# A change to a kernel

A Trainium2 kernel in raw Bass. Each change is traced through the code before it is run; then its result is given, and at the end why.

## The inputs

From the reference program:

~~~python
D_MODEL = 1024
BATCH = 1
SEQ = 1024
DEPTH = 2
POOL_WINDOWS = (2, 4, 8, 16)
POOL_GROUPS = len(POOL_WINDOWS)
POOL_WIDTH = D_MODEL // 2
POOL_GROUP_DIM = POOL_WIDTH // POOL_GROUPS
DIFF_HEADS = 4
DIFF_WIDTH = D_MODEL - POOL_WIDTH
DIFF_VDIM = DIFF_WIDTH // DIFF_HEADS
DIFF_QKDIM = DIFF_VDIM // 2
AB_IN = POOL_WIDTH + 3 * DIFF_WIDTH
Q_BLOCK = 128
ROPE_THETA = 10000.0
MLSTM_HEADS = 4
MLSTM_V_WIDTH = D_MODEL
MLSTM_VDIM = MLSTM_V_WIDTH // MLSTM_HEADS
MLSTM_QKDIM = MLSTM_VDIM // 2
MLSTM_QK_WIDTH = MLSTM_HEADS * MLSTM_QKDIM
MLSTM_IN = 2 * MLSTM_QK_WIDTH + 2 * MLSTM_V_WIDTH + 2 * MLSTM_HEADS
MLSTM_CONV = 4
MLSTM_CHUNK = 64
D_FF = 2816
FFN_CONV = 3
N_EVEN = (DEPTH + 1) // 2
N_ODD = DEPTH // 2
RMS_EPS = 1e-6
NEG_INF = -1e30
kernel_name = 'hybrid_pool_diffattn_mlstm_convffn'
~~~

The reference program's inputs, by name, type and shape:

~~~text
x: float32 [1, 1024, 1024]
positions: int32 [1, 1024]
ab_norm_g: float32 [1, 1024]
ab_w_in: float32 [1, 1024, 2048]
pool_w: float32 [1, 4, 128, 128]
pool_scale: float32 [1, 512]
q_norm_g: float32 [1, 64]
k_norm_g: float32 [1, 64]
lambda_q1: float32 [1, 64]
lambda_k1: float32 [1, 64]
lambda_q2: float32 [1, 64]
lambda_k2: float32 [1, 64]
subln_g: float32 [1, 128]
ab_w_out: float32 [1, 1024, 1024]
ml_norm_g: float32 [1, 1024]
ml_w_in: float32 [1, 1024, 3080]
ml_conv_w: float32 [1, 4, 1024]
ml_conv_b: float32 [1, 1024]
ml_gate_b: float32 [1, 8]
ml_out_norm_g: float32 [1, 1024]
ml_w_out: float32 [1, 1024, 1024]
ffn_norm_g: float32 [2, 1024]
ffn_w_up: float32 [2, 1024, 5632]
ffn_conv_w: float32 [2, 3, 5632]
ffn_conv_b: float32 [2, 5632]
ffn_w_down: float32 [2, 2816, 1024]
~~~

## The kernel

This version passes the check below. Parts that the changes do not touch are left out, as marked.

~~~python
import math
from contextlib import ExitStack
import concourse.bass as bass
from concourse import mybir
import numpy as np
F32 = mybir.dt.float32
F32R = mybir.dt.float32r
I32 = mybir.dt.int32
ALU = mybir.AluOpType
ACT = mybir.ActivationFunctionType
AX = mybir.AxisListType.X
P = 128
D = 1024
S = 1024
KC = D // P
TB = S // P
HALF = 512
SQ = S // 4
FIRST = 3 * P
HEADS = 4
# ... lines 21 to 24 left out
FC = DFF // P
N_PROD = 7
DOWN_ORDER = (FC - 2, 0, 1, 2, 3, FC - 1)
DOWN_SIZES = (4, 2)
LAST = len(DOWN_SIZES) - 1
PAIR0 = 4
# ... lines 31 to 38 stand in the diff
EPS = 1e-6
NEG = -1e30
LAM_INIT = 0.8 - 0.6 * math.exp(-0.3 * 0)
ROPE_THETA = 10000.0
QSCALE = QKD ** -0.5
MSCALE = P ** -0.5
# ... lines 45 to 72 left out
def program(nc, x_in, pos_in, wall, pool_w, params, lam4, consts, scratch, gated_rows, out):
    with ExitStack() as ctx:
# ... lines 75 to 125 left out
        on = at("o_normed", [P, TB, P], F32, r_res + 4 * K4)
# ... lines 127 to 218 left out
        def half(*key):
# ... lines 220 to 327 left out
        def act_stat(act, ph):
# ... lines 329 to 333 left out
            act.activation(sqt[:, :].rearrange("p (i a) -> p i a", i=TB), src, ACT.Copy).then_inc(stat_act[ph], 1)
            act.wait_ge(stat_pe[ph], 2)
            act.activation(rbc[:, :], dn[:, 0, :], ACT.Copy).then_inc(stat_act[ph], 1)
        def act_stat_factors(act, ph):
# ... lines 338 to 342 left out
            act.activation(sqt[:, :].rearrange("p (i a) -> p i a", i=TB), src, ACT.Copy).then_inc(stat_act[ph], 1)
        def act_stat_rows(act, ph):
            act.wait_ge(stat_pe[ph], 2)
            act.activation(rbc[:, :], dn[:, 0, :], ACT.Copy).then_inc(stat_act[ph], 1)
# ... lines 347 to 352 left out
        def act_norm_high(act, ph, c, X, src, ready, value):
            act.wait_ge(ready, value)
            act.activation(X[0][:, c, :], src, ACT.Copy, scale=pc(PC_NORM + ph * KC + c)).then_inc(xt_hi[ph], 1)
# ... lines 356 to 365 left out
        def dve_norm(dve, ph, c, X, src):
            dve.wait_ge(xt_hi[ph], c + 1)
            dve.scalar_tensor_tensor(X[1][:, c, :], src, pc(PC_NORM + ph * KC + c), X[0][:, c, :].bitcast(F32),
                                     ALU.mult, ALU.subtract).then_inc(xt_lo[ph], 1)
# ... lines 370 to 456 left out
        def act_copy_stat(act, g, m):
# ... lines 458 to 461 left out
            act.activation(std[:, 16 * m:16 * m + 16], sums, ACT.Copy).then_inc(xt_free, 1)
# ... lines 463 to 472 left out
        def act_wide(act, g):
# ... lines 474 to 479 left out
            act.activation(wide_rows(g)[:, :].rearrange("p (i a) -> p i a", i=16), src, ACT.Copy).then_inc(wide, 1)
# ... lines 481 to 526 left out
        def sp_tables(sp):
# ... lines 528 to 531 left out
            for t, table in ((1, cosT), (0, sinT)):
                packed = scratch[t, :, 0:SQ].rearrange("(s f) j -> f s j", s=4)
                for a in range(4):
                    to = table[32 * a:32 * a + 32, :].rearrange("f (s j) -> f s j", s=4)
                    sp.dma_start(to, packed).then_inc(tab_in, 16)
# ... lines 537 to 645 left out
        def act_OT_half(act, h, t):
            key = ("OT", h, t)
            xt_filled(act, key)
            act.activation(cat0[:, POOL_G + h, t * HALF:(t + 1) * HALF], xt, ACT.Copy, scale=sub8[:, 0:1]).then_inc(xt_free, 1)
# ... lines 650 to 657 left out
        def act_OT_last(act):
            act.wait_ge(ot_pe, 1)
            act.activation(cat0[:, POOL_G + HEADS - 1, :], pj[:, 0, :], ACT.Copy, scale=sub8[:, 0:1]).then_inc(pj_free[0], 1)
        def pool_group(t):
            return POOL_G - 1 - t
        def pe_PW(pe, t):
# ... lines 664 to 667 left out
            for half in range(2):
                o = half_take(pe, ("PW", t, half))
                pe.matmul(o, pwt[:, g * P:(g + 1) * P], prr[:, half * HALF:(half + 1) * HALF], start=True, stop=True).then_inc(pw_done, 1)
        def act_PW(act, t, halves=(0, 1)):
            g = pool_group(t)
            for half in halves:
                act.wait_ge(pw_done, 2 * t + half + 1)
                half_done(act.activation(cat0[:, g, half * HALF:(half + 1) * HALF], bank(("PW", t, half)), ACT.Copy,
                                         scale=pc(PC_POOL + g)), ("PW", t, half))
        def dve_pool(dve, t, part):
# ... lines 678 to 709 left out
            dve.tensor_tensor(prr[:, 0:w - 1], src[:, PAD:PAD + w - 1], pu[:, PAD:PAD + w - 1], ALU.subtract).then_inc(pool_r, 1)
# ... lines 711 to 798 left out
        def act_copyT(act, h, i, g):
# ... lines 800 to 808 left out
            act.activation(wT[:, idx % 2, 0:width], xt[:, 0:width], ACT.Copy).then_inc(xt_free, 1)
        def act_PV(act, h, i):
# ... lines 811 to 816 left out
            act.activation(osb[:, i, :], po, ACT.Copy, scale=rinv[:, r:r + 1]).then_inc(o_copy, 1)
# ... lines 818 to 838 left out
        def act_first_cut(act, n):
            act.wait_ge(first_in[n], 16)
            act.activation(whi[:, n, 0:FIRST], raw[:, n, 0:FIRST], ACT.Copy).then_inc(first_high, 1)
        def dve_first_cut(dve, n):
            dve.wait_ge(first_high, n + 1)
            dve.tensor_tensor(wlo[:, n, 0:FIRST], raw[:, n, 0:FIRST], whi[:, n, 0:FIRST].bitcast(F32),
                              ALU.subtract).then_inc(first_ready, 1)
        def act_rest_cut(act, n, at0=FIRST):
            act.wait_ge(w_in[n], 16)
            act.activation(whi[:, n, at0:D], raw[:, n, at0:D], ACT.Copy).then_inc(w_high, 1)
        def dve_rest_cut(dve, n, at0=FIRST):
            dve.wait_ge(w_high, td(n + 1))
            dve.tensor_tensor(wlo[:, n, at0:D], raw[:, n, at0:D], whi[:, n, at0:D].bitcast(F32),
                              ALU.subtract).then_inc(w_ready, 1)
        def act_mixer0(act):
# ... lines 854 to 866 left out
            def angles():
                act.wait_ge(s_pos, 16)
                act.activation(ang[:, :], posi[:, 0:SQ], ACT.Copy, scale=posi[:, SQ:SQ + 1].bitcast(F32)).then_inc(turn_in, 1)
                act.wait_ge(turn_in, 1)
                act.activation(turni[:, :], ang[:, :], ACT.Copy, scale=1.0 / (2 * math.pi)).then_inc(turn_in, 1)
# ... lines 872 to 1153 left out
        def act_cat(act, l, c, X, src):
            act.activation(X[0][:, c, :], src, ACT.Copy).then_inc(cat_hi[l], 1)
        def dve_cat(dve, l, q, c, X, src):
            dve.wait_ge(cat_hi[l], q + 1)
            dve.tensor_tensor(X[1][:, c, :], src, X[0][:, c, :].bitcast(F32), ALU.subtract).then_inc(cat_lo[l], 1)
# ... lines 1159 to 1183 left out
        def act_out_chunk(act, f, c):
# ... lines 1185 to 1189 left out
            if c % 2 == 0:
                evacuated(act, j)
                act.activation(f.X[0][:, c, 0:HALF], res[:, c, 0:HALF], ACT.Copy, scale=gain(f, c)).then_inc(xt_hi[ph], 1)
                act.wait_ge(t1_made, f.l * KC // 2 + c // 2 + 1)
                act.activation(f.X[0][:, c, HALF:S], f.t1[c // 2], ACT.Copy, scale=gain(f, c)).then_inc(xt_hi[ph], 1)
# ... lines 1195 to 1197 left out
        def act_pair_base(act, f, p):
            if p:
                act.wait_ge(tt_made, f.l * SUMS + 3 * p - 1)
            evacuated(act, jobs[f"out{f.l}", 2 * p])
            act.activation(rbc[:, :], res[:, 2 * p, :], ACT.Copy, scale=gain(f, 2 * p)).then_inc(t_base, 1)
        def act_pair_high(act, f, p):
            act.wait_ge(tt_made, f.l * SUMS + 3 * p + 3)
# ... lines 1205 to 1233 left out
        def dve_out_low(dve, f, c):
            ph = 2 * f.l + 1
            evacuated(dve, jobs[f"out{f.l}", c])
            if c % 2 == 0:
                dve.tensor_tensor(f.t1[c // 2], res[:, c, HALF:S], res[:, c, 0:HALF], ALU.subtract).then_inc(t1_made, 1)
                for half, x in enumerate((res[:, c, 0:HALF], f.t1[c // 2])):
                    dve.wait_ge(t1_made, f.l * KC // 2 + c // 2 + 1)
                    dve.wait_ge(xt_hi[ph], 3 * (c // 2) + half + 1)
                    at0 = half * HALF
                    dve.scalar_tensor_tensor(f.X[1][:, c, at0:at0 + HALF], x, gain(f, c), f.X[0][:, c, at0:at0 + HALF].bitcast(F32),
                                             ALU.mult, ALU.subtract).then_inc(xt_lo[ph], 1)
            else:
# ... lines 1246 to 1249 left out
                dve.scalar_tensor_tensor(f.X[1][:, c, :], res[:, c, :], gain(f, c), f.X[0][:, c, :].bitcast(F32),
                                         ALU.mult, ALU.subtract).then_inc(xt_lo[ph], 1)
        def dve_pair_sums(dve, f, p):
# ... lines 1253 to 1260 left out
            dve.scalar_tensor_tensor(t3, res[:, c, HALF:S], gain(f, c), rbc[:, HALF:S],
                                     ALU.mult, ALU.subtract).then_inc(tt_made, 1)
            dve.wait_ge(tt_made, f.l * SUMS + 3 * p + 1)
            dve.tensor_tensor(t2, t3, rbc[:, 0:HALF], ALU.add).then_inc(tt_made, 1)
            dve.wait_ge(tt_made, f.l * SUMS + 3 * p + 2)
            dve.scalar_tensor_tensor(t4, res[:, c, 0:HALF], gain(f, c), t2,
                                     ALU.mult, ALU.subtract).then_inc(tt_made, 1)
        def dve_pair_low(dve, f, p):
            dve.wait_ge(tt_hi, f.l * KC // 2 + p + 1)
            for at0, src in f.whole[p]:
                to = slice(at0, at0 + src.shape[1])
                ins = dve.tensor_tensor(f.tl[:, p, to], src, f.th[:, p, to].bitcast(F32), ALU.subtract)
# ... lines 1273 to 1290 left out
        t1_made, t_base, tt_made, tt_hi, tt_lo = (sem(x) for x in ("t1_made", "t_base", "tt_made", "tt_hi", "tt_lo"))
        c_high, c_ready, s_made, prod_done = (sem(x) for x in ("c_high", "c_ready", "s_made", "prod_done"))
        p1_copied, parts = sem("p1_copied"), sem("parts")
        center, taps, silu_done, gated = (sem(x) for x in ("center", "taps", "silu_done", "gated"))
        act_hi, act_lo = sem("act_hi"), sem("act_lo")
        a_out, dn_full, down_added = (sem(x) for x in ("a_out", "dn_full", "down_added"))
        STAGES = 4
        a_in = [sem(f"a_in{i}") for i in range(STAGES)]
        SH = 8
        STAGED = [p for p in range(len(DOWN_ORDER)) if DOWN_ORDER[p] < FC - 2]
        FIRST_PRODS = ("a11", "s1", "a12", "s4", "s2", "s3", "a22")
        PRODS = ("a11", "s2", "s3", "s1", "a22", "a12", "s4")
# ... lines 1303 to 1311 left out
        ALL_PARTS = len(FIRST_PARTS) + len(PARTS) * (FC - 1)
        def block_parts(m):
            shared = ("v22", "v21", "v12") if m >= N_BLOCK - 2 else ()
            return ("u1",) * (m >= 2) + ("u2",) + shared + ("e22", "c22", "e21", "a11", "c12")
        def block_part(m, name):
# ... lines 1317 to 1327 stand in the diff
            def __init__(self, l):
                self.l = l
                self.X = (XB, XA)[l]
                self.T0 = (T_FFN0, T_FFN1)[l]
                self.T1 = self.T0 + 2 * FC
# ... lines 1333 to 1348 left out
                self.ab = at(f"ffn_gated{l}", [P, 2, S], F32, r_m1)
                self.a = [self.ab[:, i, :] for i in range(2)]
                hi, lo = (at(f"act_{x}_buf{l}", [P, 4, S], F32R, far + o * K4) for x, o in (("hi", 0), ("lo", 8)))
                late = [at(f"act_last{l}_{i}", [P, S], F32R, r)[:, :] for i, r in enumerate((far + 14 * K4, far + 15 * K4, near + 7 * K4, near + 15 * K4))]
                self.hi = [hi[:, i, :] for i in range(4)] + late[0:4:2]
                self.lo = [lo[:, i, :] for i in range(4)] + late[1:4:2]
                self.stage = at(f"act_stage{l}", [P, 2 * STAGES, S], F32, near)
                self.pair_stage = [at(f"pair_stage{l}_{i}", [P, 7 * HALF], F32, r) for i, r in enumerate((near, far + 4 * K4))]
# ... lines 1357 to 1360 left out
                self.pair = [(halves[2 * i], halves[2 * i + 1]) for i in range(4)]
                self.u = [at(f"down_u{l}_{i}", [P, 2, HALF], F32, r) for i, r in enumerate((r_rbc, r_m1))]
# ... lines 1363 to 1372 left out
            def g_tile(self, j):
                return self.T0 + 2 * j + (j == 0) + DOWN_SIZES[0] * (j >= FC)
            def u_tile(self, j):
                return self.T0 + 2 * j + (j != 0) + DOWN_SIZES[0] * (j >= FC)
# ... lines 1377 to 1412 left out
        def act_cut(act, f, t):
# ... lines 1414 to 1416 left out
            if t < 2 * W_RING:
                act.wait_ge(tile_done, td(f.T0 - W_RING + t // 2 + 1))
            elif first <= t < first + 2 * W_RING:
                act.wait_ge(tile_done, td(f.T1 + DOWN_SIZES[0] - W_RING + (t - first) // 2 + 1))
            else:
                act.wait_ge(prod_done, f.l * N_PROD * N_UP + t - 2 * W_RING + 1)
            if name[0] == "a":
                raw_landed(act, f.g_tile(j) if name == "a22" else f.u_tile(j))
            else:
                act.wait_ge(s_made, f.l * 4 * N_UP + 4 * j + int(name[1]))
            act.activation(f.cut(t, whi), f.source(j, name), ACT.Copy).then_inc(c_high, 1)
        def pool_low(pool, f, j, name):
            t = prod(j, name) - 1
            pool.wait_ge(c_high, f.l * N_PROD * N_UP + t + 1)
            pool.tensor_tensor(f.cut(t, wlo), f.source(j, name), f.cut(t, whi).bitcast(F32), ALU.subtract).then_inc(c_ready, 1)
        def pool_s1(pool, f, j):
            raw_landed(pool, f.g_tile(j))
            if j:
                pool.wait_ge(c_ready, f.l * N_PROD * N_UP + prod(j - 1, "s4"))
# ... lines 1436 to 1438 left out
        def pool_s2(pool, f, j):
            raw_landed(pool, f.u_tile(j))
            pool.wait_ge(s_made, f.l * 4 * N_UP + 4 * j + 1)
            if j:
                pool.wait_ge(c_ready, f.l * N_PROD * N_UP + prod(j - 1, "s2"))
            pool.tensor_tensor(wsum[1][:, :], wsum[0][:, :], f.source(j, "a11"), ALU.subtract).then_inc(s_made, 1)
        def pool_s3(pool, f, j):
            raw_landed(pool, f.g_tile(j))
            raw_landed(pool, f.u_tile(j))
            if j:
                pool.wait_ge(c_ready, f.l * N_PROD * N_UP + prod(j - 1, "s3"))
            pool.tensor_tensor(wsum[2][:, :], f.source(j, "a11"), f.source(j, "a21"), ALU.subtract).then_inc(s_made, 1)
        def pool_s4(pool, f, j):
            pool.wait_ge(s_made, f.l * 4 * N_UP + 4 * j + 3)
            pool.wait_ge(c_ready, f.l * N_PROD * N_UP + prod(j, "s1"))
            pool.tensor_tensor(wsum[0][:, :], f.source(j, "a12"), wsum[1][:, :], ALU.subtract).then_inc(s_made, 1)
        def pe_room(pe, f, j, name):
# ... lines 1456 to 1467 left out
            else:
                pe.wait_ge(parts, l * LAYER_PARTS + part(j - 1, {"a11": "c11", "s1": "c12", "s2": "u2", "s3": "c21"}[name]))
# ... lines 1470 to 1479 left out
        def pe_product(pe, f, j, name):
            t = prod(j, name) - 1
            pe.wait_ge(c_ready, f.l * N_PROD * N_UP + t + 1)
# ... lines 1483 to 1491 left out
            ins.then_inc(prod_done, 1)
# ... lines 1493 to 1498 left out
        def pe_down(pe, f, c, d, inner):
            size, n = DOWN_SIZES[c], chunk_tile(f, c, d)
# ... lines 1501 to 1503 left out
            if inner[0] == 0:
# ... lines 1505 to 1507 left out
                elif e == 1:
                    pe.wait_ge(parts, f.l * LAYER_PARTS + part(FC - 1, "c12"))
                elif e == 2:
                    pe.wait_ge(silu_done, f.l * FC + FC)
                elif e == 3:
                    pe.wait_ge(gated, f.l * FC + FC)
                elif c == LAST and d < 4:
                    pe.wait_ge(parts, f.l * LAYER_PARTS + block_part(N_BLOCK - 1, ("a11", "u2", "e21", "c12")[d]))
                else:
                    pe.wait_ge(down_added, f.l * KC * len(DOWN_SIZES) + e - 3)
            sides = ((0,), (1,)) if f.l and c == LAST and d == KC - 1 else ((0, 1),)
            for side in sides:
                for i in inner:
                    p = chunk_at(c) + i
                    pe.wait_ge(act_lo, f.l * AC + act_at(p) + 1)
                    at0 = P * size * (d % per) + P * i
                    for q, (w, x) in enumerate(((whi, f.hi), (whi, f.lo), (wlo, f.hi))):
# ... lines 1525 to 1529 left out
        def pe_block(pe, f, m, name):
            l, j, c = f.l, FC + m, m // 2
            t = prod(j, name) - 1
            pe.wait_ge(c_ready, l * N_PROD * N_UP + t + 1)
# ... lines 1534 to 1538 left out
            elif name == "a22":
                pe.wait_ge(parts, l * LAYER_PARTS + block_part(m, "e22"))
            elif name == "s4":
                pe.wait_ge(parts, l * LAYER_PARTS + block_part(m, "c22"))
            elif m == 0:
                pe.wait_ge(down_added, l * KC * len(DOWN_SIZES) + KC - 3 + ("a11", "s2", "s3", "s1").index(name))
            else:
                pe.wait_ge(parts, l * LAYER_PARTS + block_part(m - 1, {"a11": "a11", "s2": "u2", "s3": "e21", "s1": "c12"}[name]))
            more = name in ("a12", "a22", "s4")
# ... lines 1548 to 1555 stand in the diff
                                        start=(not more and q == 0 and i == 0), stop=(q == 1 and i == 2), skip_group_check=more)
            ins.then_inc(prod_done, 1)
        def pe_ffn(pe, l):
            f = Ffn_of[l]
            for name in FIRST_PRODS:
                pe_product(pe, f, 0, name)
                if name == "s4":
                    pe_stat(pe, 2 * l + 1, 0)
                if name == "s2":
# ... lines 1565 to 1568 left out
            for i in range(DOWN_SIZES[0]):
                for d in (0, 1):
                    pe_down(pe, f, 0, d, (i,))
            for d in range(2, KC):
                pe_down(pe, f, 0, d, range(DOWN_SIZES[0]))
            for m in range(N_BLOCK):
                for name in PRODS:
                    pe_block(pe, f, m, name)
            for d in range(KC):
                pe_down(pe, f, LAST, d, range(DOWN_SIZES[LAST]))
        def dve_u2(dve, f, j):
            dve.wait_ge(prod_done, f.l * N_PROD * N_UP + prod(j, "s2"))
            dve.wait_ge(p1_copied, f.l * (FC + 2) + j + 1)
            dve.tensor_tensor(f.v[0][:, :], f.B, f.v[0][:, :], ALU.add).then_inc(parts, 1)
        def dve_u3(dve, f, j):
            dve.wait_ge(prod_done, f.l * N_PROD * N_UP + prod(j, "s3"))
            dve.wait_ge(parts, f.l * LAYER_PARTS + part(j, "u2"))
            dve.tensor_tensor(f.v[1][:, :], f.E, f.v[0][:, :], ALU.add).then_inc(parts, 1)
        def dve_c22(dve, f, j):
            dve.wait_ge(prod_done, f.l * N_PROD * N_UP + prod(j, "s1"))
# ... lines 1589 to 1593 left out
        def dve_c21(dve, f, j):
            dve.wait_ge(prod_done, f.l * N_PROD * N_UP + prod(j, "a22"))
# ... lines 1596 to 1602 left out
        def dve_c11(dve, f, j):
            dve.wait_ge(prod_done, f.l * N_PROD * N_UP + prod(j, "a12"))
# ... lines 1605 to 1610 left out
        def dve_c12(dve, f, j):
            dve.wait_ge(prod_done, f.l * N_PROD * N_UP + prod(j, "s4"))
# ... lines 1613 to 1621 left out
            dve.wait_ge(center, f.l * 2 * FC + 2 * j + m + 1)
            dve.wait_ge(parts, f.l * LAYER_PARTS + part(j, ("hg", "hu")[m]))
            dve.scalar_tensor_tensor(y[:, 2:S], h[:, 0:S - 2], f.tap(j, m, 0), y[:, 2:S], ALU.mult, ALU.add).then_inc(taps, 1)
            dve.wait_ge(taps, f.l * 4 * FC + 4 * j + 2 * m + 1)
            dve.scalar_tensor_tensor(y[:, 1:S], h[:, 0:S - 1], f.tap(j, m, 1), y[:, 1:S], ALU.mult, ALU.add).then_inc(taps, 1)
        def dve_gated(dve, f, j):
# ... lines 1628 to 1634 stand in the diff
            b11, b12, b21, b22 = (f.ab[:, i, h * HALF:(h + 1) * HALF] for i in range(2) for h in range(2))
            at0 = f.l * SUMS + 3 * (KC // 2) + 4 * r
            dve.wait_ge(a_out, 16 * (f.l * A_OUT + out_at(PAIR0 + 2 * r + 1)))
            dve.tensor_tensor(b22, b22, b12, ALU.subtract).then_inc(tt_made, 1)
            dve.wait_ge(tt_made, at0 + 1)
            dve.tensor_tensor(b12, b12, b11, ALU.subtract).then_inc(tt_made, 1)
            dve.wait_ge(tt_made, at0 + 2)
# ... lines 1642 to 1654 stand in the diff
            dve.wait_ge(parts, f.l * LAYER_PARTS + block_part(m, name))
        def dve_block_prod(dve, f, m, name):
            dve.wait_ge(prod_done, f.l * N_PROD * N_UP + prod(FC + m, name))
        def dve_block(dve, f, m):
            u = f.u[m % 2][:, :, :]
            if m >= 2:
                dve_block_prod(dve, f, m, "a11")
                dve_block_done(dve, f, m - 2, "u2")
                dve_block_add(dve, f, m, "u1", u, f.block_room("a11"))
            dve_block_prod(dve, f, m, "s2")
# ... lines 1665 to 1667 left out
            else:
                dve.wait_ge(p1_copied, f.l * (FC + 2) + FC + m + 1)
                dve.wait_ge(down_added, f.l * KC * len(DOWN_SIZES) + KC)
            dve_block_add(dve, f, m, "u2", u, f.block_room("s2"))
            if m >= N_BLOCK - 2:
                dve_block_done(dve, f, m, "u2")
                for row, half in ((1, 1), (1, 0), (0, 1)):
                    to = f.res_of(m, row, half)
                    dve.tensor_tensor(to, u, to, ALU.add).then_inc(parts, 1)
# ... lines 1677 to 1694 stand in the diff
            dve.wait_ge(act_hi, f.l * AC + act_at(p) + 1)
            dve.tensor_tensor(f.lo[p], f.gated_source(p), f.hi[p].bitcast(F32), ALU.subtract).then_inc(act_lo, 1)
        def act_p1(act, f, j):
            act.wait_ge(prod_done, f.l * N_PROD * N_UP + prod(j, "a11"))
            if j:
                act.wait_ge(parts, f.l * LAYER_PARTS + part(j - 1, "c12"))
            act.activation(f.v[0][:, :], f.A, ACT.Copy).then_inc(p1_copied, 1)
# ... lines 1702 to 1709 left out
        def act_silu(act, f, j):
            act.wait_ge(taps, f.l * 4 * FC + 4 * j + 2)
            if j:
                act.wait_ge(gated, f.l * FC + j)
            act.activation(f.sg[:, :], f.y[0], ACT.Silu).then_inc(silu_done, 1)
# ... lines 1715 to 1721 stand in the diff
                act.wait_ge(prod_done, f.l * N_PROD * N_UP + prod(FC - 1, "a22"))
            else:
                act.wait_ge(prod_done, f.l * N_PROD * N_UP + N_PROD * (N_UP - 2))
            act.activation(f.hi[p], f.gated_source(p), ACT.Copy).then_inc(act_hi, 1)
        def act_block_u(act, f, m):
# ... lines 1727 to 1757 stand in the diff
            elif n < f.T1 + DOWN_SIZES[0]:
                act.wait_ge(tile_done, td(n - W_RING + 1))
            else:
                act.wait_ge(prod_done, f.l * N_PROD * N_UP + N_PROD * N_UP - 4 + 2 * (n - f.T1 - DOWN_SIZES[0] - 2 * N_BLOCK))
            raw_landed(act, n)
            act.activation(whi[:, n % W_RING, :], raw[:, n % RAW_RING, :], ACT.Copy).then_inc(w_high, 1)
        def pool_down_low(pool, n):
            pool.wait_ge(w_high, td(n + 1))
            pool.tensor_tensor(wlo[:, n % W_RING, :], raw[:, n % RAW_RING, :], whi[:, n % W_RING, :].bitcast(F32),
                               ALU.subtract).then_inc(w_ready, 1)
        def dve_down(dve, f, c, d):
            n, e = chunk_tile(f, c, d), KC * c + d
            parts_of = 2 if f.l and c == LAST and d == KC - 1 else 1
            for t in range(parts_of):
# ... lines 1772 to 1777 left out
                half = slice(t * S // parts_of, (t + 1) * S // parts_of)
                dve.tensor_tensor(res[:, d, half], f.room(e)[:, half], res[:, d, half], ALU.add).then_inc(down_added, 1)
        def down_final(f, d):
            return down_added, f.l * KC * len(DOWN_SIZES) + KC * LAST + d + 1
        def dve_ffn(dve, l):
# ... lines 1783 to 1793 left out
            dve_u2(dve, f, 1)
            dve_u3(dve, f, 1)
            dve_taps(dve, f, 0, 1)
            dve_gated(dve, f, 0)
            for j in range(1, FC - 1):
# ... lines 1799 to 1804 stand in the diff
                dve_c11(dve, f, j)
                dve_taps(dve, f, j, 0)
                if j >= PAIR0 + 2 and j % 2 == 0:
                    dve_pair_t(dve, f, (j - PAIR0 - 2) // 2)
# ... lines 1809 to 1818 stand in the diff
            dve_c11(dve, f, j)
            dve_gated_low(dve, f, 1)
            dve_c12(dve, f, j)
            dve_gated_low(dve, f, 2)
            dve_gated_low(dve, f, 3)
            dve_hg(dve, f, j)
            dve_hu(dve, f, j)
            dve_taps(dve, f, j, 0)
            dve_taps(dve, f, j, 1)
            dve_gated(dve, f, j)
# ... lines 1829 to 1835 stand in the diff
            f, ph = Ffn_of[l], 2 * l + 1
            act_cut(act, f, 2 * W_RING)
            act_stat_factors(act, ph)
            act_cut(act, f, N_PROD)
            act_stat_rows(act, ph)
# ... lines 1841 to 1860 left out
            for p in range(DOWN_SIZES[0]):
                act_gated_high(act, f, p)
                if p == 0:
                    act_down_high(act, f, f.T1 + 1)
            act_center(act, f, FC - 1, 0)
            act_down_high(act, f, f.T1 + 2)
# ... lines 1867 to 1901 stand in the diff
            job(kind + "_m", 0)
        for h in range(HEADS):
            job("o0", h)
            job("o1", h)
            if h < HEADS - 1:
# ... lines 1907 to 1911 left out
        def raw_free(sp, m):
            for f in Ffn_of:
                for j in ((m - f.T0) // 2, (m - f.T0 - DOWN_SIZES[0]) // 2):
                    if 0 <= j < N_UP and m == f.u_tile(j):
                        sp.wait_ge(c_ready, f.l * N_PROD * N_UP + prod(j, "a12"))
                        sp.wait_ge(s_made, f.l * 4 * N_UP + 4 * j + 4)
                        return
                    if 0 <= j < N_UP and m == f.g_tile(j):
                        sp.wait_ge(c_ready, f.l * N_PROD * N_UP + prod(j, "a22"))
                        sp.wait_ge(s_made, f.l * 4 * N_UP + 4 * j + 3)
                        return
            sp.wait_ge(w_ready, td(m + 1))
        def sp_load(sp, n):
            if n >= RAW_RING:
                raw_free(sp, n - RAW_RING)
            sp.dma_start(raw[:, n % RAW_RING, :], wall[n, :, :]).then_inc(w_in[n % RAW_RING], 16)
        def pool_cut(pool, n, s, per):
            if n == T_MIX1:
                pool.wait_ge(prod_done, N_PROD * N_UP)
            elif n >= W_RING:
                pool.wait_ge(tile_done, td(n - W_RING + 1))
            pool_cut_free(pool, n, s, per)
        def pool_cut_free(pool, n, s, per):
            r, w = s % RAW_RING, s % W_RING
            pool.wait_ge(w_in[r], per)
            pool.tensor_tensor(whi[:, w, :], raw[:, r, :], ones[:, 0:1].to_broadcast([P, D]), ALU.mult).then_inc(w_high, 1)
            pool.wait_ge(w_high, td(n + 1))
            pool.tensor_tensor(wlo[:, w, :], raw[:, r, :], whi[:, w, :].bitcast(F32), ALU.subtract).then_inc(w_ready, 1)
        def sp_gated_out(sp, f, j):
# ... lines 1941 to 1948 stand in the diff
            eng.wait_ge(a_out, 16 * (f.l * A_OUT + out_at(i)))
            eng.dma_start(f.gated_source(p), gated_rows[i // 2, :, i % 2 * S:(i % 2 + 1) * S]).then_inc(a_in[q], 16)
# ... lines 1951 to 1961 stand in the diff
            for n in range(f.T1, f.T1 + 3):
                sp_load(sp, n)
            sp.wait_ge(prod_done, l * N_PROD * N_UP + prod(FC - 1, "s1"))
            for q in range(STAGES - 1):
                gated_in(sp, f, q)
            for n in range(f.T1 + 3, f.T1 + FC):
                sp_load(sp, n)
        def pool_ffn(pool, l):
# ... lines 1970 to 1974 left out
            pool_low(pool, f, 0, "a11")
# ... lines 1976 to 1981 left out
            pool_low(pool, f, 0, "s2")
            pool_low(pool, f, 0, "s3")
            pool_low(pool, f, 0, "a22")
            for j in range(1, N_UP):
                if j == FC:
                    for n in range(f.T1, f.T1 + DOWN_SIZES[0]):
                        pool_down_low(pool, n)
                pool_low(pool, f, j, "a11")
                pool_s1(pool, f, j)
                pool_s2(pool, f, j)
                pool_low(pool, f, j, "s2")
# ... lines 1993 to 1999 left out
            for n in range(f.T1 + DOWN_SIZES[0] + 2 * N_BLOCK, f.T1 + FC):
# ... lines 2001 to 2206 left out
        def act_first_wide(act):
            act.wait_ge(stat_dve[2], 1)
            src = rstd[:, 0:TB].rearrange("p (i a) -> p i a", a=1).to_broadcast([P, TB, P])
            act.activation(sqt[:, :].rearrange("p (i a) -> p i a", i=TB), src, ACT.Copy).then_inc(stat_act[2], 1)
        def act_first_rbc(act):
            act.wait_ge(stat_pe[2], 2)
            act.activation(rbc[:, :], dn[:, 0, :], ACT.Copy).then_inc(stat_act[2], 1)
# ... lines 2214 to 2337 left out
        def pe_HT(pe, h):
            for half in range(2):
                pe.wait_ge(hn_done, 2 * h + half + 1)
# ... lines 2341 to 2391 left out
        def act_sig(act, h, half):
            evacuated(act, job1(f"o{half}", h))
            act.activation(so[:, half, :], so[:, half, :], ACT.Sigmoid).then_inc(m_sig, 1)
        def act_gates(act):
            act.wait_ge(g_turned, 1)
            act.activation(g_in[:, :], g_ps, ACT.Copy).then_inc(g_turned, 1)
# ... lines 2398 to 2504 left out
        def dve_gates_carry(dve):
# ... lines 2506 to 2516 left out
            dve.tensor_tensor(g_dlog[:, :], g_mp[:, :], g_mx[:, :], ALU.subtract).then_inc(g_dve, 1)
        def dve_gates_tables(dve):
# ... lines 2519 to 2523 left out
            dve.tensor_tensor(g_den[:, :], g_ncm[:, :], g_b[:, :], ALU.subtract).then_inc(g_dve, 1)
# ... lines 2525 to 2569 left out
        def dve_HT(dve, h, half):
            key = (f"HT{half}", h)
            src = ax_full(dve, key)
            dve.wait_ge(m_sig, 2 * h + half + 1)
            dve.scalar_tensor_tensor(cat1[:, 2 * h + half, :], src, pc(PC_OUTG + 2 * h + half), so[:, half, :],
                                     ALU.mult, ALU.mult).then_inc(m_cat, 1)
            dve.wait_ge(m_cat, 2 * h + half + 1)
# ... lines 2577 to 2644 left out
        def sp_layer1(sp):
            sp.dma_start(cst[:, :], consts[1, :, P:(1 + N_CB) * P]).then_inc(s_const, 16)
            for n in range(T_MIX1, T_OUT1 + 4):
                if n == tile1("o0", 0) + 3:
                    sp.wait_ge(g_act, 6)
                    for at0, table in ((0, g_ncm), (32, g_scale)):
                        to = scratch[KC, at0:at0 + HEADS, :].rearrange("h (c t) -> (h c) t", c=TB)
                        sp.dma_start(to, table[:, :]).then_inc(s_rows_out, 16)
# ... lines 2653 to 2740 left out
        def _(act):
# ... lines 2742 to 2753 left out
            for t in range(2):
                act.wait_ge(added, value + t)
                half = slice(t * HALF, (t + 1) * HALF)
# ... lines 2757 to 2794 left out
        part = np.concatenate([first[k] for k in ks], 1)
# ... lines 2796 to 2839 left out
def kernel(**inputs):
# ... lines 2841 to 2858 left out
    scratch = nc.dram_tensor("scratch", (KC + 1, P, S), F32).ap()
    gated_rows = nc.dram_tensor("gated_rows", (FC // 2, P, 4 * S), F32).ap()
# ... lines 2861 to 2865 left out
~~~

## The check

Each version is built for the chip and then run in the instruction-level simulator with its race detector on. The run must end, and the outputs must be finite and agree with the reference within bounds. A version can fail by a data race, a semaphore race, a deadlock, NaN or inf, wrong values, a read of memory that it has not written, or a refusal by the build. The simulator fills memory that was never written with NaN and refuses most reads of bytes that still belong to an earlier tile. The race detector takes semaphore waits and drains, with what follows from them, as order. Queue order serves between TensorE's matmuls and transposes, except in the row-tile case below; on another engine it does not order a compute instruction's write after an earlier compute instruction's read, whatever the distance. It also counts as data races, when nothing orders them, two engines on one PSUM bank and 32-partition quadrant, reads included; two matmuls from different row tiles of one tiling mode into one bank and quadrant; and two Pool instructions in which different Q7 cores both read or both write the same 16 partitions, the cores being counted from each operand's start partition. A wait on an engine's compute instruction covers its earlier compute instructions. Most reads of SBUF or PSUM bytes last written under another tensor's name are refused, padding included.

## Change 1, to the kernel above

~~~diff
--- before.py
+++ after.py
@@ -31,8 +31,8 @@
 N_PAIR = 8
 N_BLOCK = N_PAIR
 N_UP = FC + N_BLOCK
-AC = len(DOWN_ORDER) + N_PAIR
-A_OUT = FC - 2 + N_PAIR
+AC = len(DOWN_ORDER) + 2 * N_PAIR
+A_OUT = FC - 2 + 2 * N_PAIR
 SUMS = 3 * (KC // 2) + 4 * N_PAIR
 ML_DV = 256
 ML_CONV = 4
@@ -1317,11 +1317,11 @@
             return ALL_PARTS + sum(len(block_parts(i)) for i in range(m)) + block_parts(m).index(name) + 1
         LAYER_PARTS = block_part(N_BLOCK - 1, "c12")
         def act_at(p):
-            return p if p < DOWN_SIZES[0] else p + N_PAIR
-        def pair_at(q):
-            return DOWN_SIZES[0] + q
+            return p if p < DOWN_SIZES[0] else p + 2 * N_PAIR
+        def pair_at(q, part):
+            return DOWN_SIZES[0] + 2 * q + part
         def out_at(j):
-            return j + 1 + max(0, (j - PAIR0) // 2)
+            return j + 1 + 2 * max(0, (j - PAIR0) // 2)
         def chunk_at(c):
             return sum(DOWN_SIZES[:c])
         class Ffn:
@@ -1548,8 +1548,8 @@
             room = f.block_room(name)
             for d in range(2):
                 for q in range(2):
-                    if name == "a11" and d == 0:
-                        pe.wait_ge(act_lo, l * AC + pair_at(2 * c + q) + 1)
+                    if name in ("a11", "s2") and d == 0:
+                        pe.wait_ge(act_lo, l * AC + pair_at(2 * c + q, name == "s2") + 1)
                     at0 = (2 * d + q) * P
                     for i, (w, x) in enumerate(((whi, 0), (whi, 1), (wlo, 0))):
                         ins = pe.matmul(room[:, d * HALF:(d + 1) * HALF], f.cut(t, w)[:, at0:at0 + P], f.pair_block(2 * c + q, x, name),
@@ -1628,7 +1628,7 @@
             dve.wait_ge(silu_done, f.l * FC + j + 1)
             dve.wait_ge(taps, f.l * 4 * FC + 4 * j + 4)
             if j >= 2:
-                before = out_at(j - 2) if j < PAIR0 + 2 else out_at(j - 2 - j % 2 + 1) + 1
+                before = out_at(j - 2) if j < PAIR0 + 2 else out_at(j - 1 - j % 2) + 1 + j % 2
                 dve.wait_ge(a_out, 16 * (f.l * A_OUT + before))
             dve.tensor_tensor(f.a[j % 2], f.sg[:, :], f.y[1], ALU.mult).then_inc(gated, 1)
         def dve_pair_t(dve, f, r):
@@ -1642,13 +1642,12 @@
             dve.tensor_tensor(b11, b11, b22, ALU.add).then_inc(tt_made, 1)
             dve.wait_ge(tt_made, at0 + 3)
             dve.tensor_tensor(b21, b21, b11, ALU.subtract).then_inc(tt_made, 1)
-        def dve_pair_split(dve, f, q):
-            dve.wait_ge(act_hi, f.l * AC + pair_at(q) + 1)
+        PIECE = ((0, 3 * HALF), (3 * HALF, 7 * HALF))
+        def dve_pair_low_half(dve, f, q, half):
+            a, b = PIECE[half]
+            dve.wait_ge(act_hi, f.l * AC + pair_at(q, half) + 1)
             hi, lo = f.pair[(q + 2) % 4]
-            src = f.pair_stage[q == 1]
-            for i, (a, b) in enumerate(((0, 3 * HALF), (3 * HALF, 7 * HALF))):
-                ins = dve.tensor_tensor(lo[i], src[:, a:b], hi[i].bitcast(F32), ALU.subtract)
-            ins.then_inc(act_lo, 1)
+            dve.tensor_tensor(lo[half], f.pair_stage[q == 1][:, a:b], hi[half].bitcast(F32), ALU.subtract).then_inc(act_lo, 1)
         def dve_block_add(dve, f, m, name, to, room):
             dve.tensor_tensor(to, room.rearrange("p (a s) -> p a s", a=2), to, ALU.add).then_inc(parts, 1)
         def dve_block_done(dve, f, m, name):
@@ -1677,18 +1676,21 @@
                 dve_block_done(dve, f, m, "v12")
             dve_block_prod(dve, f, m, "s3")
             dve_block_add(dve, f, m, "e22", f.res_of(m, 1, 1), f.block_room("s3"))
-            if m + 2 < N_PAIR:
-                dve_pair_split(dve, f, m + 2)
-            elif m == N_BLOCK - 2:
-                for p in range(DOWN_SIZES[0], len(DOWN_ORDER)):
-                    dve_gated_low(dve, f, p)
             dve_block_prod(dve, f, m, "s1")
             dve_block_done(dve, f, m, "e22")
             dve_block_add(dve, f, m, "c22", f.res_of(m, 1, 1), f.block_room("s1"))
+            if m + 2 < N_PAIR:
+                dve_pair_low_half(dve, f, m + 2, 0)
+            elif m == N_BLOCK - 2:
+                dve_gated_low(dve, f, DOWN_SIZES[0])
             dve_block_prod(dve, f, m, "a22")
             dve_block_add(dve, f, m, "e21", f.res_of(m, 1, 0), f.block_room("a22"))
             dve_block_prod(dve, f, m, "a12")
             dve_block_add(dve, f, m, "a11", f.res_of(m, 0, 0), f.block_room("a12"))
+            if m + 2 < N_PAIR:
+                dve_pair_low_half(dve, f, m + 2, 1)
+            elif m == N_BLOCK - 2:
+                dve_gated_low(dve, f, DOWN_SIZES[0] + 1)
             dve_block_prod(dve, f, m, "s4")
             dve_block_add(dve, f, m, "c12", f.res_of(m, 0, 1), f.block_room("s4"))
         def dve_gated_low(dve, f, p):
@@ -1715,7 +1717,7 @@
         def act_gated_high(act, f, p):
             if p in STAGED:
                 q = STAGED.index(p)
-                act.wait_ge(a_in[q], 16 * (f.l * (N_PAIR + 1 if q < 2 else 1) + 1))
+                act.wait_ge(a_in[q], 16 * (f.l * (N_PAIR + 1 if q < 2 else N_PAIR // 2 + 1) + (N_PAIR // 2 + 1 if q == 3 else 1)))
             else:
                 act.wait_ge(gated, f.l * FC + DOWN_ORDER[p] + 1)
             if p < DOWN_SIZES[0]:
@@ -1727,31 +1729,37 @@
             act.wait_ge(prod_done, f.l * N_PROD * N_UP + prod(FC + m, "a11"))
             room = f.block_room("a11").rearrange("p (a s) -> p a s", a=2)
             act.activation(f.u[m % 2][:, :, :], room, ACT.Copy).then_inc(p1_copied, 1)
-        def act_pair_load(act, f, q):
+        def act_pair_load(act, f, q, half):
             if q == 1:
                 act.wait_ge(gated, f.l * FC + FC)
+            elif q == 0:
+                act.wait_ge(prod_done, f.l * N_PROD * N_UP + N_PROD * FC)
+                act.wait_ge(act_lo, f.l * AC + DOWN_SIZES[0])
             else:
-                act.wait_ge(prod_done, f.l * N_PROD * N_UP + N_PROD * FC)
-                act.wait_ge(act_lo, f.l * AC + pair_at(q))
-            act.wait_ge(a_out, 16 * (f.l * A_OUT + out_at(PAIR0 + 2 * q + 1) + 1))
+                act.wait_ge(act_lo, f.l * AC + pair_at(q - 1 if q > 2 else 0, half) + 1)
+            act.wait_ge(a_out, 16 * (f.l * A_OUT + out_at(PAIR0 + 2 * q + 1) + 2 * half))
             row, to = gated_rows[PAIR0 // 2 + q], f.pair_stage[q == 1]
-            act.dma_start(to[:, 0:HALF], row[:, 0:HALF]).then_inc(a_in[q % 2], 16)
-            act.dma_start(to[:, HALF:7 * HALF], row[:, S:4 * S]).then_inc(a_in[q % 2], 16)
-        def act_pair_split(act, f, q):
-            act.wait_ge(a_in[q % 2], 16 * (f.l * (N_PAIR + 1) + 1 + 2 * (q // 2 + 1)))
+            if half:
+                act.dma_start(to[:, 3 * HALF:7 * HALF], row[:, 2 * S:4 * S]).then_inc(a_in[2 + q % 2], 16)
+            else:
+                act.dma_start(to[:, 0:HALF], row[:, 0:HALF]).then_inc(a_in[q % 2], 16)
+                act.dma_start(to[:, HALF:3 * HALF], row[:, S:2 * S]).then_inc(a_in[q % 2], 16)
+        def act_pair_split(act, f, q, half):
+            a, b = PIECE[half]
+            if half:
+                act.wait_ge(a_in[2 + q % 2], 16 * (f.l * (N_PAIR // 2 + 1) + (q % 2 == 0) + q // 2 + 1))
+            else:
+                act.wait_ge(a_in[q % 2], 16 * (f.l * (N_PAIR + 1) + 1 + 2 * (q // 2 + 1)))
             if q < 2:
                 act.wait_ge(prod_done, f.l * N_PROD * N_UP + N_PROD * FC)
                 act.wait_ge(act_lo, f.l * AC + DOWN_SIZES[0])
                 act.wait_ge(gated, f.l * FC + FC)
             elif q < 4:
                 act.wait_ge(tile_done, td(f.T1 + DOWN_SIZES[0]))
-                act.wait_ge(act_lo, f.l * AC + pair_at(2))
+                act.wait_ge(act_lo, f.l * AC + pair_at(2, 0))
             else:
                 act.wait_ge(prod_done, f.l * N_PROD * N_UP + N_PROD * (FC + q // 2 * 2 - 2))
-            hi, src = f.pair[(q + 2) % 4][0], f.pair_stage[q == 1]
-            for i, (a, b) in enumerate(((0, 3 * HALF), (3 * HALF, 7 * HALF))):
-                ins = act.activation(hi[i], src[:, a:b], ACT.Copy)
-            ins.then_inc(act_hi, 1)
+            act.activation(f.pair[(q + 2) % 4][0][half], f.pair_stage[q == 1][:, a:b], ACT.Copy).then_inc(act_hi, 1)
         def act_down_high(act, f, n):
             if n < f.T1 + W_RING:
                 act.wait_ge(prod_done, f.l * N_PROD * N_UP + N_PROD * FC - 4 + 2 * (n - f.T1))
@@ -1799,6 +1807,7 @@
                 if j > 1:
                     dve_u2(dve, f, j)
                     dve_u3(dve, f, j)
+                    dve_gated(dve, f, j - 1)
                 dve_c22(dve, f, j)
                 dve_c21(dve, f, j)
                 dve_hg(dve, f, j)
@@ -1809,10 +1818,10 @@
                 dve_c12(dve, f, j)
                 dve_hu(dve, f, j)
                 dve_taps(dve, f, j, 1)
-                dve_gated(dve, f, j)
             j = FC - 1
             dve_u2(dve, f, j)
             dve_u3(dve, f, j)
+            dve_gated(dve, f, j - 1)
             dve_c22(dve, f, j)
             dve_c21(dve, f, j)
             dve_gated_low(dve, f, 0)
@@ -1829,7 +1838,8 @@
             for d in range(KC):
                 dve_down(dve, f, 0, d)
                 if d in (3, 6):
-                    dve_pair_split(dve, f, d // 6)
+                    for half in range(2):
+                        dve_pair_low_half(dve, f, d // 6, half)
             for m in range(N_BLOCK):
                 dve_block(dve, f, m)
         def act_ffn(act, l):
@@ -1867,35 +1877,45 @@
             act_silu(act, f, FC - 1)
             act_center(act, f, FC - 1, 1)
             first = N_PROD * FC
-            act_pair_load(act, f, 0)
+            for half in range(2):
+                act_pair_load(act, f, 0, half)
             act_down_high(act, f, f.T1 + 3)
-            act_pair_load(act, f, 1)
+            for half in range(2):
+                act_pair_load(act, f, 1, half)
             act_cut(act, f, first)
             act_cut(act, f, first + 1)
-            act_pair_split(act, f, 0)
+            for half in range(2):
+                act_pair_split(act, f, 0, half)
             act_cut(act, f, first + 2)
             act_cut(act, f, first + 3)
-            act_pair_split(act, f, 1)
-            act_pair_load(act, f, 2)
+            for half in range(2):
+                act_pair_split(act, f, 1, half)
+            for half in range(2):
+                act_pair_load(act, f, 2, half)
             act_cut(act, f, first + 4)
             act_cut(act, f, first + 5)
             for m in range(N_BLOCK):
+                q = m + 2
                 for i in range(N_PROD):
                     t = first + N_PROD * m + i + 5
                     if first + 2 * W_RING <= t < N_PROD * N_UP:
                         act_cut(act, f, t)
                     if i == 0 and m < 2:
                         act_block_u(act, f, m)
-                    if i == 2 and m + 2 < N_PAIR:
-                        act_pair_split(act, f, m + 2)
-                    if i == 2 and m == N_BLOCK - 2:
+                    if i == 1 and 2 < q < N_PAIR:
+                        act_pair_load(act, f, q, 1)
+                    if i == 1 and q == N_PAIR:
+                        act.wait_ge(act_lo, f.l * AC + pair_at(N_PAIR, 0))
+                        gated_in(act, f, STAGES - 1)
+                    if i == 2 and q < N_PAIR:
+                        act_pair_split(act, f, q, 0)
+                    if i == 4 and q < N_PAIR:
+                        act_pair_split(act, f, q, 1)
+                    if i == 4 and q == N_PAIR:
                         for p in range(DOWN_SIZES[0], len(DOWN_ORDER)):
                             act_gated_high(act, f, p)
-                    if i == 5 and m + 3 < N_PAIR:
-                        act_pair_load(act, f, m + 3)
-                    if i == 5 and m == N_BLOCK - 3:
-                        act.wait_ge(act_lo, f.l * AC + pair_at(N_PAIR))
-                        gated_in(act, f, STAGES - 1)
+                    if i == 5 and q + 1 < N_PAIR:
+                        act_pair_load(act, f, q + 1, 0)
                     if m == N_BLOCK - 1 and i in (3, 5):
                         act_down_high(act, f, f.T1 + DOWN_SIZES[0] + 2 * N_BLOCK + i // 5)
         for kind in ("v0", "v1", "q", "k"):
@@ -1941,8 +1961,9 @@
             sp.wait_ge(gated, f.l * FC + j + 1)
             sp.dma_start(gated_rows[j // 2, :, j % 2 * S:(j % 2 + 1) * S], f.a[j % 2]).then_inc(a_out, 16)
         def sp_pair_out(sp, f, r):
-            sp.wait_ge(tt_made, f.l * SUMS + 3 * (KC // 2) + 4 * r + 4)
-            sp.dma_start(gated_rows[PAIR0 // 2 + r, :, 2 * S:4 * S], f.ab[:, :, :].rearrange("p a s -> p (a s)")).then_inc(a_out, 16)
+            for i in range(2):
+                sp.wait_ge(tt_made, f.l * SUMS + 3 * (KC // 2) + 4 * r + 3 + i)
+                sp.dma_start(gated_rows[PAIR0 // 2 + r, :, (2 + i) * S:(3 + i) * S], f.a[i]).then_inc(a_out, 16)
         def gated_in(eng, f, q):
             p = STAGED[q]
             i = DOWN_ORDER[p]
@@ -1951,11 +1972,11 @@
         def sp_ffn(sp, l):
             f = Ffn_of[l]
             for j in range(FC):
-                sp_load(sp, f.T0 + 2 * j)
                 if j >= 3:
                     sp_gated_out(sp, f, j - 3)
-                    if j - 3 > PAIR0 and j % 2 == 0:
-                        sp_pair_out(sp, f, (j - 3 - PAIR0) // 2)
+                sp_load(sp, f.T0 + 2 * j)
+                if j - 3 > PAIR0 and j % 2 == 0:
+                    sp_pair_out(sp, f, (j - 3 - PAIR0) // 2)
                 sp_load(sp, f.T0 + 2 * j + 1)
             sp_gated_out(sp, f, FC - 3)
             sp_pair_out(sp, f, N_PAIR - 1)
~~~

### Trace

1. Hunks in order.
- Constants: `AC` 14 to 22; `A_OUT` becomes `FC - 2 + 16`. With D_FF 2816, FC is 22, so `A_OUT` goes from 28 to 36.
- `act_at`, `pair_at(q, part)`, `out_at`: indices into `act_hi`, `act_lo`, `a_out`.
- `pe_block`: a second `act_lo` wait, for "s2".
- `dve_gated`: new `a_out` value before writing `f.a[j % 2]`.
- `dve_pair_low_half`: one subtract and one `act_lo` increment per half.
- `dve_block`: low halves and `dve_gated_low` moved.
- `act_gated_high`: new `a_in` values.
- `act_pair_load`, `act_pair_split`: per half; half 1 uses `a_in[2 + q % 2]`; `pair_stage`, `gated_rows`.
- `dve_ffn`: `dve_gated(j - 1)` moved into trip j; halves in the down loop.
- `act_ffn`: reordered loads and splits.
- `sp_pair_out`: two DMAs; `sp_ffn`: gated store moved before `sp_load`.

2. Numbering of `a_out`. SP issues g0..g5 (1..6), pair 0 (7, 8), g6 (9), g7 (10), pair 1 (11, 12), up to g19 and pair 7. `out_at(5)` = 6, `out_at(6)` = 9, `out_at(19)` = 20 + 14 = 34, and pair 7 gives 35, 36 = `A_OUT`. The constants agree.

3. `dve_gated`, j = 6: `out_at(5) + 1` = 7, the store of `f.a[0]` in pair 0. j = 7: `out_at(5) + 2` = 8, the store of `f.a[1]`. j = 20: `out_at(19) + 1` = 35; j = 21: 36. As issue indices these are right.

4. Can the count 16·7 be met by different increments? `sp_pair_out` issues DMA 7 after `tt_made` reaches `4 * r + 3`, then DMA 8 after `4 * r + 4`, with no wait on `a_out` between them. Both increment `a_out`. On DVE, `dve_pair_t(0)` runs in trip 6 after `dve_taps(6, 0)`, so both `tt_made` values are reached there. `dve_gated(6)` waits `a_out >= 112` only in trip 7, after `dve_u2` and `dve_u3`. Nothing holds DMA 8 back until DMA 7 has completed, and nothing holds it behind the wait. From 96, the value 112 is reached by DMA 7 alone, by DMA 8 alone, or by a mix. The Trainium skill, "DMA: Bandwidth & Descriptors", states that completion is not FIFO per issuing engine, and that with two DMAs in flight on one semaphore the later one's increments can fill the count of the earlier. The wait at 112 is therefore ambiguous, and the write `f.a[0]` behind it is not ordered after DMA 7's read of `f.a[0]`. This holds for every r, in both layers.

5. How did the old numbering avoid this? The pair store was one DMA, count 7. It was issued after `dve_pair_t` had waited for `out_at(5)` = 6, so it was alone in flight. `dve_gated(6)` waited for 7 before g6 could be produced. In `dve_pair_t(r)` the wait `out_at(PAIR0 + 2 * r + 1)` covers g4 and g5 together, with no later DMA possible before it passes. That stays so: r = 0 waits 6, r = 1 waits 10, and pair r is issued only afterwards. The value 7 is the first wait that falls inside a group of two concurrent DMAs.

6. Does moving `dve_gated` disturb the early counts? `dve_gated(2)` waits count 1 (g0). SP issues g1 after `gated >= 2` at j = 4, behind `sp_load(T0 + 7)`, whose `raw_free` waits depend on `RAW_RING`. That value is left out, so whether g1 may overlap the wait at 16 cannot be settled from the printed lines. For `dve_gated(7)` at 8: g6 (9) may be issued once `gated >= 7`, after DMA 8 but with no wait on its completion. If DVE does not yet know DMA 8 complete by then, the value 128 can be filled by g6.

7. Deadlock from the move? `dve_pair_t(0)` in trip 6 needs g5. `dve_gated(5)` now runs earlier in trip 6. SP issues g5 at j = 8 before `sp_load(T0 + 16)`, after load T0 + 15, which needs the pool work on tile T0 + 15 − `RAW_RING`. The ring size is not printed; the reorder removes one load from in front of the store. `act_silu(j)` waits `gated >= j`, which comes from `dve_gated(j - 1)` in trip j, ahead of `dve_taps(j, 0)`, which silu needs anyway. `dve_gated(j - 1)` needs `silu_done >= j`, and the ACT loop that places it is left out. The lines with the write-after-read waits on `f.y[1]` are left out as well.

8. `a_in` counts per layer. `a_in[0]`, `a_in[1]`: one staged load plus 4 × 2 = 9 = `N_PAIR + 1`. `a_in[2]`: staged plus q = 0, 2, 4, 6, total 5. `a_in[3]`: q = 1, 3, 5, 7, then staged, total 5. `act_pair_split` half 1: q = 0 waits 2, q = 1 waits 1, q = 7 waits 4. `act_gated_high` q = 3 waits 5. Each matches, and each half-0 wait covers both of its DMAs.

9. Byte ranges. Half 0: `row[0:HALF]` and `row[S:2S]` into `0:3 * HALF`, 512 + 1024 elements. Half 1: `row[2S:4S]`, 2048, into `3 * HALF:7 * HALF`. The same mapping as before. The `a_out` waits for q = 0 are 6 and 8; these run after `act_silu(FC - 1)`. For q = 7 half 1 the value is 36.

10. Order of `act_hi` and `act_lo`. ACT: highs p = 0..3 (1..4), splits (0,0), (0,1), (1,0), (1,1) (5..8), then (q,0), (q,1) up to 20, then p = 4, 5 at `act_at(4) + 1` = 21 and 22. DVE increments in the same order. `pair_at(q, half) + 1` = 5 + 2q + half agrees.

11. Reuse of `pair_stage[0]`. Load (2, half) waits `pair_at(0, half) + 1` = 5 or 6, the DVE read of q = 0. Load (3, 0) waits 9, the low half (2, 0). Load (3, 1) waits 10, which is (2, 1). The DVE read follows the ACT read through `act_hi`. `gated_in` at q = 8 waits 20, the last low half, which closes the overwrite of the stage.

12. Cycles in the block phase. At m = 1, i = 1, ACT waits for the low half (2, 1), which follows product "a12" of block 0, index first + 5. Its cut was issued before the loop, and split (2, 1) at m = 0, i = 4. At m, i = 5, ACT waits (m + 2, 0), which follows "s1" of block m, cut earlier. At m = 6 DVE waits `act_hi` 21 after "c22"; ACT reaches i = 4 after a cut needing `prod_done` at t − 2·`W_RING` + 1. The code's `first + 5` pattern gives 2·`W_RING` = 6, so that is product 4 of block 6, "s1", already done. No cycle shows here.

13. `pe_block`. "a11" waits half 0 and "s2" waits half 1 for both q; later products follow in TensorE order. Which half each name reads is in `pair_block`, which is left out; "a11" would need to read only half 0.

14. Weighing. The certain new fault is step 4: on every schedule the two pair stores are in flight without order, and `dve_gated(6)` waits at 112, between them. It is met in trip 7 of layer 0's feed-forward part, before the block phase. The unordered write of `f.a[0]` follows from that wait, so the ambiguity of the wait comes first and a data race report is the second possibility. The forecast is a semaphore race on `a_out`.

Verdict before the run: it fails with a semaphore race (chance of passing: 14 in 100).

### Result

The version failed with a semaphore race.

~~~text
SemaphoreRace: DVE (I-18995) waits for semaphore $219 a_out >= 112, which can be met by SP (I-429) (incremented it to 112) and also by SP (I-431) (incremented it to 128): on hardware the wait may pass after either.
~~~

## Trying a fix

Step 4 found this: the DVE wait for `a_out >= 112` is `dve_gated(6)`; I-429 and I-431 are pair 0's two stores, raising it to 112 and 128. Each store's increment needs the previous one complete, so SP must wait before issuing.

~~~diff
--- before.py
+++ after.py
@@ -1960,8 +1960,11 @@
         def sp_gated_out(sp, f, j):
             sp.wait_ge(gated, f.l * FC + j + 1)
+            if j:
+                sp.wait_ge(a_out, 16 * (f.l * A_OUT + out_at(j) - 1))
             sp.dma_start(gated_rows[j // 2, :, j % 2 * S:(j % 2 + 1) * S], f.a[j % 2]).then_inc(a_out, 16)
         def sp_pair_out(sp, f, r):
             for i in range(2):
                 sp.wait_ge(tt_made, f.l * SUMS + 3 * (KC // 2) + 4 * r + 3 + i)
+                sp.wait_ge(a_out, 16 * (f.l * A_OUT + out_at(PAIR0 + 2 * r + 1) + i))
                 sp.dma_start(gated_rows[PAIR0 // 2 + r, :, (2 + i) * S:(3 + i) * S], f.a[i]).then_inc(a_out, 16)
         def gated_in(eng, f, q):
~~~

Within a layer every increment of `a_out` now follows the completed increment before it, so 112 and 128 each name one store, and g6 waits for 8 completed stores. The added waits concern only stores SP has already issued, so they form no cycle. What remains is a second fault hidden by the first: the moved `dve_gated` against left-out uses of `f.y`, or the unprinted `pair_block` against the new split of `act_lo`. Passing is somewhat more likely than not. Chance of passing: 68 in 100.

The patched version passed the check.

The pass confirms the `a_out` cause; the patched version was not run on a chip. The patch cures it but orders more than needed. "Each store's increment needs the previous one complete" is false: `dve_pair_t(1)` waits for 10, so g6 and g7 could overlap. That overlap and that of the two pair stores are given up; waiting in `dve_gated` for both pair stores is another place. No run tested either of the two added waits alone.

## Why change 1 failed

The rule that decides the case comes from the Trainium skill, "DMA: Bandwidth & Descriptors": completion is not FIFO per issuing engine, and a later DMA's increments can fill an earlier one's count. An increment that a wait does not count is harmless if it follows the wait or the counted increments; here DMA 8's follows neither. Before the change one store wrote out both `f.a[0]` and `f.a[1]`, issued after the wait for 6, and `dve_gated(6)` waited for 7 before g6 could be issued. A chip is exposed too: DVE could overwrite `f.a[0]` while the 7th store still reads it.

The trace in hindsight. Step 4 decided it. In the patched version g6 is issued only after the count has reached 8 stores. Step 4 leaves the base `f.l * SUMS + 3 * (KC // 2)` out of its `tt_made` values. Its "by DMA 8 alone" goes too far for a chip: both stores cover 128 partitions and use the same 16 engines, and on each engine a semaphore write lands only after every earlier write. DMA 8 can therefore fill the count early only in a mix, while a slower engine still has its part of DMA 7 to do. The pass settles, in the simulator and for the patched version, the deadlock doubt in step 7 and `pair_block` in step 13. It does not settle step 6's doubt about the wait at 16 for the failing version, because the patch also orders g1 after g0. Step 12 inferred 2·`W_RING` = 6 rather than reading it.

To carry over. When one DMA is split into two on the same semaphore with no wait between them, check every wait on that semaphore for a value that falls between the two. A wait is safe at the count of all DMAs that can have been issued by that point. At a lower count it is safe if every DMA it leaves out is ordered after the wait or after the completion of those it counts.
